# A change to a kernel

A Trainium2 kernel in raw Bass. Each change is traced through the code before it is run; then its result is given, and at the end why.

## The inputs

From the reference program:

~~~python
D_MODEL = 2048
BATCH = 1
SEQ = 512
DEPTH = 1
DEC_BATCH = 1
DEC_SEQ = 32
PAST_LEN = 128
CHUNK = 64
Q_BLOCK = 128
EPS = 1e-6
NEG_INF = -1e30
N_MOD = 6
MLA_HEADS = 8
QK_NOPE = 128
QK_ROPE = 64
V_HEAD = 128
KV_LORA = 512
ROPE_THETA = 10000.0
FOX_HEADS = 8
FOX_HEAD_DIM = 128
FORGET_BIAS_INIT = 2.0
PEER_HEADS = 8
N_KEYS = 128
N_EXPERTS = N_KEYS * N_KEYS
PEER_QDIM = 256
PEER_TOPK = 16
PEER_BLOCK = 128
MLA_Q_COLS = MLA_HEADS * (QK_NOPE + QK_ROPE)
FOX_COLS = FOX_HEADS * FOX_HEAD_DIM
SPLIT_0 = MLA_Q_COLS
SPLIT_1 = SPLIT_0 + KV_LORA
SPLIT_2 = SPLIT_1 + QK_ROPE
SPLIT_3 = SPLIT_2 + 3 * FOX_COLS
SPLIT_4 = SPLIT_3 + FOX_HEADS
SPLIT_5 = SPLIT_4 + D_MODEL
IN_COLS = SPLIT_5 + D_MODEL
kernel_name = "mla_fox_peer_streaming_encoder_step"
_drawn_inputs = setup_inputs
def setup_inputs(seed: int = 0) -> dict:
    key = jax.random.key(seed)
    ks = jax.random.split(key, 32)
    nrm = lambda k, shape, sc: jax.random.normal(k, shape, jnp.float32) * sc
    d = D_MODEL
    return {
        'x_prompt': nrm(ks[0], (BATCH, SEQ, d), 1.0),
        'x_sample': nrm(ks[1], (DEC_BATCH, DEC_SEQ, d), 1.0),
        'c_prompt': nrm(ks[2], (BATCH, d), 1.0),
        'c_sample': nrm(ks[3], (DEC_BATCH, d), 1.0),
        'cache_mla_latent': nrm(ks[4], (DEPTH, DEC_BATCH, PAST_LEN, KV_LORA), 1.0),
        'cache_mla_krope': nrm(ks[5], (DEPTH, DEC_BATCH, PAST_LEN, QK_ROPE), 1.0),
        'cache_fox_k': nrm(ks[6], (DEPTH, DEC_BATCH, PAST_LEN, FOX_HEADS, FOX_HEAD_DIM), 1.0),
        'cache_fox_v': nrm(ks[7], (DEPTH, DEC_BATCH, PAST_LEN, FOX_HEADS, FOX_HEAD_DIM), 1.0),
        'cache_fox_logf': jax.nn.log_sigmoid(nrm(ks[8], (DEPTH, DEC_BATCH, PAST_LEN, FOX_HEADS), 1.0) + FORGET_BIAS_INIT),
        'w_ada': nrm(ks[9], (DEPTH, d, N_MOD * d), 0.5 * d ** -0.5),
        'b_ada': nrm(ks[10], (DEPTH, N_MOD * d), 0.02),
        'norm1_g': 1.0 + nrm(ks[11], (DEPTH, d), 0.02),
        'w_in': nrm(ks[12], (DEPTH, d, IN_COLS), d ** -0.5),
        'fox_fbias': FORGET_BIAS_INIT + nrm(ks[13], (DEPTH, FOX_HEADS), 0.5),
        'kv_norm_g': 1.0 + nrm(ks[14], (DEPTH, KV_LORA), 0.02),
        'w_ukv': nrm(ks[15], (DEPTH, KV_LORA, MLA_HEADS * (QK_NOPE + V_HEAD)), KV_LORA ** -0.5),
        'w_o_mla': nrm(ks[16], (DEPTH, MLA_HEADS * V_HEAD, d), (MLA_HEADS * V_HEAD) ** -0.5),
        'w_o_fox': nrm(ks[17], (DEPTH, FOX_COLS, d), FOX_COLS ** -0.5),
        'w_out': nrm(ks[18], (DEPTH, d, d), d ** -0.5),
        'norm2_g': 1.0 + nrm(ks[19], (DEPTH, d), 0.02),
        'peer_wq': nrm(ks[20], (DEPTH, d, PEER_HEADS * PEER_QDIM), d ** -0.5),
        'peer_keys1': nrm(ks[21], (DEPTH, N_KEYS, PEER_QDIM // 2), (PEER_QDIM // 2) ** -0.5),
        'peer_keys2': nrm(ks[22], (DEPTH, N_KEYS, PEER_QDIM // 2), (PEER_QDIM // 2) ** -0.5),
        'peer_u': nrm(ks[23], (DEPTH, N_EXPERTS, d), d ** -0.5),
        'peer_v': nrm(ks[24], (DEPTH, N_EXPERTS, d), 1.0),
        'final_g': 1.0 + nrm(ks[25], (d,), 0.02),
    }
def setup_inputs(seed=0):
    import zlib
    import numpy as np
    out = dict(_drawn_inputs(seed))
    spreads = {}
    factors = {'cache_mla_krope': 2.912,
     'cache_fox_logf': 20.399,
     'norm1_g': 2.987,
     'kv_norm_g': 2.995,
     'final_g': 7.396,
     'norm2_g': 2.872}
    for name, (base, spread) in spreads.items():
        noise = np.random.default_rng([zlib.crc32(name.encode()), seed]).standard_normal(out[name].shape)
        drawn = base * np.exp(spread * noise) if base else spread * noise
        out[name] = __import__('jax').numpy.asarray(drawn.astype(out[name].dtype))
    for name, factor in factors.items():
        out[name] = (out[name] * factor).astype(out[name].dtype)
    return out
~~~

## The kernel

This version passes the check below. Parts that the changes do not touch are left out, as marked.

~~~python
import numpy as np
import concourse.bass as bass
from concourse import mybir
from contextlib import ExitStack
D, TP, TS, PAST = 2048, 512, 32, 128
T = TP + TS
P = 128
KC = D // P
NH, HD, ROPE, LORA = 8, 128, 64, 512
NKEY = T + PAST
QT = TP // P
NT = QT + 1
HALF = T // 2
KHALF = NKEY // 2
CHUNK = 64
EPS = 1e-6
NEG = -1e30
SC_MLA = float(HD + ROPE) ** -0.5
SC_FOX = float(HD) ** -0.5
PH, NK, TOPK = 8, 128, 16
SLOTS = PH * TOPK
RING = 4
FB = 8
GR = 4
N_MOD = 6 * KC
ADA_A = 2 * KC
CKV, KRF, FOXV, MLAV = 4, 1, 8, 2
B_CKV = ADA_A
B_KRF = B_CKV + CKV
B_MLAV = B_KRF + KRF
B_MLA = B_MLAV + MLAV
B_FOXV = B_MLA + 4 * NH
B_FOX = B_FOXV + FOXV
B_MERGE = B_FOX + 4 * NH
B_OUT = B_MERGE + 4 * KC
B_WQ = B_OUT + 2 * KC
B_UT = B_WQ + KC
DN = 3
TD = DN * P
NB = B_UT + NK * NK // P
S_AT = [(2, 0), (3, 0), (2, 128), (4, 0), (3, 256)]
S_W = [128 * (t + 1) for t in range(QT)] + [TS + PAST]
P_AT = [0, 128, 384, 768, 1280]
P_W = P_AT[-1] + S_W[-1]
PT_AT = [0, 512, 896, 1152]
PT_S = 1280
PT_W = PT_S + 2 * TS
def rows(t):
    return P if t < QT else TS
def const_layout():
    names = [("ident", P), ("stack", P), ("band", TP), ("mask_mla", P), ("mask_fox", P), ("iota", TOPK),
             ("cos", T), ("sin", T), ("ones", P), ("token", NT)]
    at, out = 0, {}
    for n, w in names:
        out[n] = (at, w)
        at += w
    return out, at
def build(nc, wstream, x_t, c_t, c_rows, b_ada, g1, g2, kvg, final_g, fbias, lat_cache, kr_cache, kf_cache, vf_cache,
          logf_cache, keys, peer_u, peer_v, aug_ones, consts, outs):
    F32, U32 = mybir.dt.float32, mybir.dt.uint32
    ACT, ALU, AX = mybir.ActivationFunctionType, mybir.AluOpType, mybir.AxisListType
    (y_p, y_s, lat_p, kr_p, kf_p, vf_p, lf_p, lat_s, kr_s, kf_s, vf_s, lf_s) = outs
    clay, cw = const_layout()
    aug_q_dram = nc.dram_tensor("aug_q", (NH, 2, T), F32).ap()
    dots_dram = nc.dram_tensor("dots_dram", (NK * NK, TD), F32).ap()
    aug_k_dram = nc.dram_tensor("aug_k", (NH, 2, NKEY), F32).ap()
    with ExitStack() as ctx:
        def sb(name, shape, dt=F32):
            return ctx.enter_context(nc.sbuf_tensor(name, shape, dt))
        def sem(name):
            return ctx.enter_context(nc.semaphore(name))
        ring = sb("ring", [P, RING, D])
        hreg = sb("hreg", [P, KC, T])
        oreg = sb("oreg", [P, KC, T])
        CW_A = 6 * NH * HD
# ... lines 76 to 83 left out
        arena = sb("arena", [P, arena_w])
        def area(name, w, p=P):
            return arena[0:p, offs[name]:offs[name] + w]
# ... lines 87 to 100 left out
        ktok = area("ktok", NT * HD).rearrange("p (t d) -> p t d", t=NT)
        merged = arena[:, 0:KC * T].rearrange("p (k t) -> p k t", k=KC)
        sg = arena[:, KC * T:KC * T + 4 * HALF].rearrange("p (n t) -> p n t", n=4)
        vring = arena[:, 0:GR * D].rearrange("p (r n) -> p r n", r=GR)
        g2b = arena[:, 4 * D:5 * D]
        h2_tok = [arena[:, 5 * D:6 * D], arena[:, 6 * D:7 * D]]
        accs = [arena[:, (7 - n % 2) * D:(8 - n % 2) * D] for n in range(QT)] + [arena[:, 5 * D:6 * D]]
        sq_junk = ring[:, 0, :]
        roff = [0]
        def route(w, pat, dt=None, **kw):
            x = arena[:, roff[0]:roff[0] + w]
            roff[0] += w
            assert roff[0] <= GR * D
            return (x if dt is None else x.bitcast(dt)).rearrange(pat, **kw)
        NL, NC = 2 * NT, TOPK * TOPK
# ... lines 116 to 130 left out
        late = sb("late", [P, 2 * D])
# ... lines 132 to 135 left out
        cn = {n: cst[:, a:a + w] for n, (a, w) in clay.items()}
# ... lines 137 to 153 left out
        dots = sb("dots", [P, FB])
        idx8 = sb("idx8", [P, 4, GR], U32)
# ... lines 156 to 160 left out
        NS = TP * SLOTS // P + TS * SLOTS // P
        SL = NT * SLOTS
        experts = late[:, D:D + SL].bitcast(U32)
        at_dot = late[:, D + SL:D + 2 * SL].bitcast(U32)
        gates = late[:, D + 2 * SL:D + 3 * SL]
        gsum = sb("gsum", [P, NT * PH])
        wts = sb("wts", [P, NS])
        pb = [ctx.enter_context(nc.psum_tensor(f"pb{i}", [P, 512], F32)) for i in range(8)]
# ... lines 169 to 198 left out
        mg_ps, sig_ok = sem("mg_ps"), sem("sig_ok")
        mg_free = [sem(f"mg_free{b}") for b in range(2)]
        x2_ok = sem("x2_ok")
        q_ok, sc_ps, sc_ok = sem("q_ok"), sem("sc_ps"), sem("sc_ok")
        rt_used = sem("rt_used")
        smx_in, smx_ok, route_ok = sem("smx_in"), sem("smx_ok"), sem("route_ok")
        g_in = [sem(f"g_in{r}") for r in range(GR)]
        g_used = [sem(f"g_used{r}") for r in range(GR)]
        a_ps = sem("a_ps")
        a_free = [sem(f"a_free{j}") for j in range(4)]
        a_st = [sem(f"a_st{j}") for j in range(2)]
        ss_in = [sem(f"ss_in{j}") for j in range(2)]
        ss_free = [sem(f"ss_free{j}") for j in range(2)]
        idx_ok = [sem("idx_row_ok"), sem("idx_dot_ok")]
        s_clear = sem("s_clear")
        pool_on, dve_on = sem("pool_on"), sem("dve_on")
        ht_ps, ht_ok = sem("ht_ps"), sem("ht_ok")
        dot_ok, gelu_ok, wt_ok = sem("dot_ok"), sem("gelu_ok"), sem("wt_ok")
        g2_ps, g2_ok, sum_ps = sem("g2_ps"), sem("g2_ok"), sem("sum_ps")
        acc_ok, acc_free, x2t_ps, y_pre, y_ss, y_rs, y_ok, y_out, y_rs2 = (
            sem("acc_ok"), sem("acc_free"), sem("x2t_ps"), sem("y_pre"), sem("y_ss"), sem("y_rs"), sem("y_ok"), [sem(f"y_out{j}") for j in range(2)], sem("y_rs2"))
        block = ctx.enter_context(nc.Block())
        UB_MLA = 2
        UB_FOX = UB_MLA + 6 * NH
        UB_OUT = UB_FOX + 4 * NH
        UB_WQ = UB_OUT + 2 * KC
        AD_A = KC // 2
        NSMALL = 7
        A_PARTS = ((0, ADA_A // 4 - 2), (ADA_A // 4 - 2, ADA_A // 4))
        ORDER = [QT - 1] + list(range(DN)) + [QT]
        D0, D1 = 2, 17
        AHEAD = SLOTS // FB // 4
        CH = FB * AHEAD
        NCH = SLOTS // CH
        TRIP, TRIP_S = SLOTS // FB, TS * SLOTS // P // FB
        @block.sync
        def _(sp):
            with sp.Fori(0, NB // RING) as i:
                for r in range(RING):
                    sp.wait_ge(w_used[r], i + 1)
                    sp.dma_start(ring[:, r, :], wstream[i * RING + r]).then_inc(w_in[r], 16)
            for b in range(NB // RING * RING, NB):
                sp.wait_ge(w_used[b % RING], b // RING + 1)
                sp.dma_start(ring[:, b % RING, :], wstream[b]).then_inc(w_in[b % RING], 16)
        @block.tensor
        def _(pe):
            def mm(out, lhsT, rhs, start=True, stop=True):
                return nc.tensor.matmul(out, lhsT, rhs, start=start, stop=stop)
            def tr(out, in_):
                p = in_.shape[0]
                return nc.tensor.transpose(out, in_, ident[0:p, 0:p])
            def blk(base, j, i=0, per=4):
                b = base + j
                pe.wait_ge(w_in[b % RING], 16 * (b // RING + 1) + 16 * (per // RING) * i)
                return b % RING
            def used(ins, slot):
                ins.then_inc(w_used[slot], 1)
            def ada_row(base, j, i, ps):
                s = blk(base, j, i)
                for k in range(KC):
                    last = mm(ps, cT[:, k, :], ring[:, s, k * P:(k + 1) * P], k == 0, k == KC - 1)
                last.then_inc(ada_ok, 1)
                pe.drain().then_inc(w_used[s], 1)
            def ada_cols(n, blocks, batch, ps):
                pe.wait_ge(row_ok, blocks)
                pe.wait_ge(col_ok, batch)
                for j in range(n):
                    last = mm(ps[:, 2 * j:2 * j + 2], mrow[:, j, :], ident[0:2, 0:2])
                last.then_inc(col_ps, 1)
            def sumsq():
                for hf in range(2):
                    mm(pb[hf][:, 0:HALF], cn["ones"], rstd[:, hf * HALF:(hf + 1) * HALF]).then_inc(ssq_ok, 1)
# ... lines 271 to 280 left out
            def token_major(base, nblk, bank0, tiles, lhs, kper, first):
                for c in range(nblk):
                    s = blk(base, c)
                    for kk in range(kper):
                        k = c * kper + kk
                        if base == B_CKV:
                            pe.wait_ge(h_ok, k + 1)
                        for t in tiles:
                            m = rows(t) if t < 5 else P
                            last = mm(pb[bank0 + t][0:m, :], lhs(k, t), ring[:, s, kk * 512:(kk + 1) * 512],
                                      k == 0, k == nblk * kper - 1)
                    used(last, s)
            def h_tile(k, t):
                return hreg[:, k, t * P:t * P + rows(t)]
# ... lines 295 to 324 left out
            def lat_tile(k, t):
                a = t * P if t < 5 else T
                return latT[:, k, a:a + (rows(t) if t < 5 else P)]
# ... lines 328 to 339 left out
            def project(s, lhs, m, src, width, unit0, i, per, ready=False):
                for hf in range(2):
                    u = unit0 + hf
                    pe.wait_ge(proj_free[hf], u // 2 + (per // 2) * i)
                    for k in range(src.shape[1]):
                        if ready and hf == 0:
                            pe.wait_ge(h_ok, KC + k + 1)
                        last = mm(pb[hf][0:m, 0:width], lhs(k), src[:, k, hf * width:(hf + 1) * width],
                                  k == 0, k == src.shape[1] - 1)
                    last.then_inc(proj, 1)
                return last
            def scores_mla(g):
                pe.wait_ge(rope_ok, 2 + 2 * (g + 1))
                pe.wait_ge(proj_free[1], UB_MLA // 2 + 3 * (g + 1))
                pe.wait_ge(proj_free[0], UB_MLA // 2 + 3 * (g + 1))
                for t in range(NT):
                    m, (b, c) = rows(t), S_AT[t]
                    q = slice(t * P, t * P + m)
                    ks = slice(0, S_W[t]) if t < QT else slice(TP, NKEY)
                    mm(pb[b][0:m, c:c + S_W[t]], qn[:, q], kn[:, ks], True, False)
                    last = mm(pb[b][0:m, c:c + S_W[t]], qr[:, q], krT[:, ks], False, True)
                last.then_inc(s_ok, 1)
# ... lines 362 to 380 left out
                def pt(bank, col, kt):
                    for t in range(kt, QT):
                        last = tr(pb[bank][:, col + (t - kt) * P:col + (t - kt + 1) * P],
                                  prob[:, P_AT[t] + kt * P:P_AT[t] + (kt + 1) * P])
                    return last
# ... lines 386 to 401 left out
            def proj_mla(i):
                s = blk(B_MLA, 2, i)
                last = project(s, lambda k: ring[:, s, k * P:(k + 1) * P], P, hreg, HALF, UB_MLA, i, 6)
                pe.drain().then_inc(w_used[s], 1)
                s2 = blk(B_MLA, 3, i)
                project(s2, lambda k: ring[:, s2, k * ROPE:(k + 1) * ROPE], ROPE, hreg, HALF, UB_MLA + 2, i, 6)
                project(s2, lambda k: ring[:, s2, KC * ROPE + k * P:KC * ROPE + (k + 1) * P], P, latT, KHALF, UB_MLA + 4, i, 6)
                pe.drain().then_inc(w_used[s2], 1)
# ... lines 410 to 426 left out
            def proj_fox(i):
                s = blk(B_FOX, 2, i)
                project(s, lambda k: ring[:, s, k * P:(k + 1) * P], P, hreg, HALF, UB_FOX, i, 4)
                pe.drain().then_inc(w_used[s], 1)
                s2 = blk(B_FOX, 3, i)
                project(s2, lambda k: ring[:, s2, k * P:(k + 1) * P], P, hreg, HALF, UB_FOX + 2, i, 4)
                pe.drain().then_inc(w_used[s2], 1)
            def keys_out(h):
                pe.wait_ge(o_ok, NH + h + 1)
                for t in range(NT):
                    m = rows(t)
                    o = pb[5][0:m, t * P:(t + 1) * P] if t < QT else pb[6][0:m, 0:P]
                    last = tr(o, kn[:, t * P:t * P + m])
                last.then_inc(kt_ps, 1)
# ... lines 441 to 456 left out
                def unit(hf, q, s, off, src, k0, n):
                    for k in range(n):
                        last = mm(pb[4 * hf + q][:, 0:HALF], ring[:, s, off + k * P:off + (k + 1) * P],
                                  src[:, k0 + k, hf * HALF:(hf + 1) * HALF], k == 0, k == n - 1)
                    return last
# ... lines 462 to 499 left out
            def gate2_rows(g):
                for k in range(KC):
                    c = 4 + k // 4
                    last = mm(pb[c][:, (k % 4) * P:(k % 4 + 1) * P],
                              mod[:, 5 * KC + k, g:g + 1].to_broadcast([P, P]), ident)
                last.then_inc(g2_ps, 1)
            def tokens_of(src, t, m, s):
                for k in range(KC):
                    last = tr(pb[4 + k // 4][0:m, (k % 4) * P:(k % 4 + 1) * P], src[:, k, t * P:t * P + m])
                last.then_inc(s, 1)
            def dense(t0, t1):
                with pe.Fori(t0, t1) as i:
                    for j in range(4):
                        s = blk(B_UT, j, i)
                        pe.wait_ge(a_free[j], i + 1)
                        for k in range(KC):
                            last = mm(pb[j][:, 0:TD], ring[:, s, k * P:(k + 1) * P], hreg[:, k, 0:TD], k == 0, k == KC - 1)
                        last.then_inc(a_ps, 1)
                        pe.drain().then_inc(w_used[s], 1)
# ... lines 519 to 527 left out
            pe.wait_ge(ht_ok, 2)
            tokens_of(oreg, QT - 1, P, x2t_ps)
            dense(D0 + 1, NK // 4)
            for n, t in enumerate(ORDER):
                if n == 0:
                    continue
                pe.wait_ge(acc_free, n)
                if t == QT:
                    gate2_rows(1)
                    pe.wait_ge(g2_ok, 2)
                tokens_of(oreg, t, rows(t), x2t_ps)
            pe.wait_ge(acc_ok, 1)
            for c in range(4):
                last = mm(pb[c][0:TS, :], cn["stack"][:, 0:TS], accs[NT - 1][:, c * 512:(c + 1) * 512])
            last.then_inc(sum_ps, 1)
        @block.scalar
        def _(act):
            def a(out, in_, fn=ACT.Copy, **kw):
                return nc.scalar.activation(out, in_, fn, **kw)
            act.dma_start(cT[:, :, :], c_t).then_inc(c_in, 16)
            act.dma_start(cst[:, :], consts).then_inc(cst_in, 16)
# ... lines 549 to 551 left out
            def root(n):
                act.wait_ge(var_ok, n + 1)
                a(rstd[:, :], rstd[:, :], ACT.Sqrt).then_inc(rstd_ok, 1)
            def norm(n, scale0):
                with act.Fori(0, KC) as k:
                    act.wait_ge(hn_ok, n * KC + k + 1)
                    act.wait_ge(cf_ok, n + 1)
                    for g, cols in enumerate((slice(0, TP), slice(TP, T))):
                        a(hreg[:, k, cols], hreg[:, k, cols], ACT.Identity, scale=cf[:, k, g:g + 1],
                          bias=mod[:, scale0 + k, g:g + 1]).then_inc(*((h_ok, 1) if g else (h_half, 1)))
            def copy_rows(n, blocks, batch, src):
                act.wait_ge(col_ps, batch)
                for j in range(n):
                    act.wait_ge(ada_ok, blocks - n + j + 1 if len(src) > 1 else blocks)
                    a(mrow[:, j, :], src[j] if len(src) > 1 else src[0][:, j * P:(j + 1) * P]).then_inc(row_ok, 1)
            def rows_trip(i):
                copy_rows(4, 4 * i + 4, i + 1, [pb[2 + j][0:2, 0:P] for j in range(4)])
# ... lines 569 to 590 left out
            def rope_copy(bank, unit, kf, u):
                act.wait_ge(proj, u)
                act.wait_ge(rope_ok, kf)
                a(rope_x, pb[bank][0:ROPE, 0:HALF])
                a(rope_r[0:32, :], pb[bank][32:64, 0:HALF])
                a(rope_r[32:64, :], pb[bank][0:32, 0:HALF])
                return act.drain()
# ... lines 598 to 626 left out
            def softmax_exp(g, scale):
                act.wait_ge(mx_ok, g + 1)
                for t in range(NT):
                    m, (b, c) = rows(t), S_AT[t]
                    a(prob[0:m, P_AT[t]:P_AT[t] + S_W[t]], pb[b][0:m, c:c + S_W[t]], ACT.Exp,
                      bias=stat[0:m, 2, t:t + 1], scale=scale, accum_out=stat[0:m, 3, t:t + 1])
                act.drain().then_inc(exp_ok, 1)
            def copy_pt(g):
                act.wait_ge(pt_ps, 3 * g + 1)
                act.wait_ge(pv_ok, g + 1)
                act.wait_ge(aug_st, 64)
                a(probT[:, 0:512], pb[5][:, :]).then_inc(pt_ok, 1)
                act.wait_ge(pt_ps, 3 * g + 2)
                a(probT[:, PT_AT[1]:PT_AT[1] + 384], pb[6][:, 0:384])
                a(probT[:, PT_AT[3]:PT_AT[3] + 128], pb[6][:, 384:512]).then_inc(pt_ok, 1)
                act.wait_ge(pt_ps, 3 * g + 3)
                a(probT[:, PT_AT[2]:PT_AT[2] + 256], pb[5][:, 0:256])
                a(probT[0:TS, PT_S:PT_S + TS], pb[5][0:TS, 256:256 + TS])
                a(probT[:, PT_S + TS:PT_S + 2 * TS], pb[5][:, 256 + TS:256 + 2 * TS]).then_inc(pt_ok, 1)
            def copy_o(g):
                act.wait_ge(pv_ok, g + 2)
                a(oreg[:, bass.ds(g, 1), 0:TP], pb[7][:, :].rearrange("p (o t) -> p o t", o=1))
                a(oreg[:, bass.ds(g, 1), TP:T], pb[5][:, 440:440 + TS].rearrange("p (o t) -> p o t", o=1))
                act.drain().then_inc(o_ok, 1)
            def evict_mla(i):
                act.wait_ge(s_ok, i)
                for hf in range(2):
                    act.wait_ge(proj, UB_MLA + hf + 1 + 6 * i)
                    a(qn[:, hf * HALF:(hf + 1) * HALF], pb[hf][:, 0:HALF]).then_inc(proj_free[hf], 1)
                for hf in range(2):
                    rope_copy(hf, 0, 2 + 2 * i + hf, UB_MLA + 2 + hf + 1 + 6 * i)
                    act.drain().then_inc(proj_free[hf], 1)
                    act.drain().then_inc(rope_in, 1)
                for hf in range(2):
                    act.wait_ge(proj, UB_MLA + 4 + hf + 1 + 6 * i)
                    a(kn[:, hf * KHALF:(hf + 1) * KHALF], pb[hf][:, 0:KHALF]).then_inc(proj_free[hf], 1)
# ... lines 663 to 677 left out
            def evict_fox(i):
                act.wait_ge(s_ok, NH + i)
                act.wait_ge(kt_ps, i)
                for hf in range(2):
                    act.wait_ge(proj, UB_FOX + hf + 1 + 4 * i)
                    a(qn[:, hf * HALF:(hf + 1) * HALF], pb[hf][:, 0:HALF], scale=SC_FOX).then_inc(proj_free[hf], 1)
                for hf in range(2):
                    act.wait_ge(proj, UB_FOX + 2 + hf + 1 + 4 * i)
                    a(kn[:, hf * HALF:(hf + 1) * HALF], pb[hf][:, 0:HALF]).then_inc(proj_free[hf], 1)
            def copy_keys(i):
                act.wait_ge(kt_ps, i + 1)
                act.wait_ge(kt_out, 32 * i)
                act.wait_ge(out_s, 16 * 4)
                a(ktok[:, 0:QT, :], pb[5][:, :].rearrange("p (t d) -> p t d", t=QT))
                a(ktok[0:TS, QT, :], pb[6][0:TS, 0:P])
                act.drain().then_inc(kt_ok, 1)
# ... lines 694 to 721 left out
            with act.Fori(0, KC // 4) as i:
                for j in range(4):
# ... lines 724 to 732 left out
                    act.drain().then_inc(sc_ok, 1)
            def dense_out(i, first=False):
                for j in range(4):
                    act.wait_ge(a_ps, 4 * i + j + 1)
                    if not first or j >= 2:
                        act.wait_ge(a_st[j % 2], 32 * i + 16 * (j // 2))
                    a(stage[:, j % 2, :], pb[j][:, 0:TD]).then_inc(a_free[j], 1)
                    act.wait_ge(a_free[j], i + 2)
                    act.dma_start(dots_dram[bass.ds(P * (4 * i + j), P), :], stage[:, j % 2, :]).then_inc(a_st[j % 2], 16)
            def to_sbuf(dst, banks, m):
                for c in range(4):
                    a(dst[0:m, c * 512:(c + 1) * 512], pb[banks + c][0:m, :])
            act.wait_ge(g2_ps, 1)
            to_sbuf(g2b, 4, P)
            act.drain().then_inc(g2_ok, 1)
            dense_out(0, True)
            act.wait_ge(ht_ps, 1)
            to_sbuf(h2_tok[0], 4, P)
            act.drain().then_inc(ht_ok, 1)
            with act.Fori(1, D0) as i:
                dense_out(i)
            act.wait_ge(ht_ps, 2)
            for g in range(4):
                for c in range(4):
                    a(h2_tok[1][32 * g:32 * g + TS, c * 512:(c + 1) * 512], pb[4 + c][0:TS, :])
            act.drain().then_inc(ht_ok, 1)
            act.wait_ge(smx_in, 1)
            a(gates[:, :], gates[:, :], ACT.Exp).then_inc(smx_ok, 1)
            with act.Fori(D0, D1) as i:
                dense_out(i)
            def gelu(n, c0, w):
                act.wait_ge(dot_ok, n + 1)
                a(wts[:, c0:c0 + w], wts[:, c0:c0 + w], ACT.Gelu).then_inc(gelu_ok, 1)
            gelu(0, (QT - 1) * SLOTS, SLOTS)
            gelu(1, QT * SLOTS, TS)
            with act.Fori(D1, NK // 4) as i:
                dense_out(i)
            def dots_in(c):
                with act.Fori(c * CH // FB, (c + 1) * CH // FB) as i:
                    for lap in range(2):
                        act.wait_ge(ss_in[lap], 16 * GR * (i + 1))
                        a(wts[:, bass.ds(FB * i + GR * lap, GR)], got[:, lap, :]).then_inc(ss_free[lap], 1)
                act.drain().then_inc(dot_ok, 1)
                gelu(2 + c, c * CH, CH)
            def finish(n, t):
                m = rows(t)
                act.wait_ge(y_pre, n + 1)
                a(sq_junk[0:m, :], accs[n][0:m, :], ACT.Square, accum_out=stat[0:m, 0, t:t + 1])
                act.drain().then_inc(y_ss, 1)
                act.wait_ge(y_rs, n + 1)
                a(stat[0:m, 1, t:t + 1], stat[0:m, 1, t:t + 1], ACT.Sqrt).then_inc(y_rs2, 1)
                act.wait_ge(y_ok, n + 1)
                dst = y_p[0, t * P:(t + 1) * P, :] if t < QT else y_s[0, :, :]
                act.dma_start(dst, accs[n][0:m, :]).then_inc(y_out[n % 2], 16)
            dots_in(0)
            for n, t in enumerate(ORDER):
                for c in range(NCH * t + 1, NCH * (t + 1) + 1):
                    if 1 <= n <= DN and c < NCH * DN:
                        dots_in(c)
                if t == QT:
                    act.wait_ge(g2_ps, 2)
                    act.wait_ge(y_ok, NT - 1)
                    to_sbuf(g2b, 4, P)
                    act.drain().then_inc(g2_ok, 1)
                finish(n, t)
            act.wait_ge(y_out[0], 16 * ((NT + 1) // 2))
            act.wait_ge(y_out[1], 16 * (NT // 2))
        @block.vector
        def _(dve):
            v = nc.vector
            def mod_out(n, batch, idx, ps):
                dve.wait_ge(col_ps, batch + 2)
                v.tensor_tensor(mod[:, bass.ds(idx, n), :], ps.rearrange("p (n g) -> p n g", g=2),
                                bad[:, bass.ds(idx, n)].rearrange("p (n o) -> p n o", o=1).to_broadcast([P, n, 2]),
                                ALU.add).then_inc(col_ok, 1)
            def mod_blocks(base, js, i, idx):
                for q, j in enumerate(js):
                    b = base + j
                    sl = b % RING
                    dve.wait_ge(w_in[sl], 16 * (b // RING + 1) + 16 * i)
                    for c in range(4):
                        cc = slice(c * 512, (c + 1) * 512)
# ... lines 815 to 817 left out
                    v.tensor_tensor_reduce(out=ring[:, sl, :], in0=ring[:, sl, :], in1=crow[:, 1, :], scale=1.0, scalar=0.0,
                                           op0=ALU.mult, op1=ALU.add, accum_out=msum[:, q, 1:2]).then_inc(w_used[sl], 1)
                dve.drain()
                n = len(js)
# ... lines 822 to 826 left out
            def norm(n):
                for hf in range(2):
                    dve.wait_ge(ssq_ok, 2 * n + hf + 1)
                    v.tensor_scalar(rstd[:, hf * HALF:(hf + 1) * HALF], pb[hf][:, 0:HALF], 1.0 / D, EPS, ALU.mult, ALU.add)
                dve.drain()
                v.reciprocal(rstd[:, :], rstd[:, :])
                dve.drain().then_inc(var_ok, 1)
            def scaled(n):
                dve.wait_ge(rstd_ok, n + 1)
                with dve.Fori(0, KC) as k:
                    v.tensor_tensor(hreg[:, bass.ds(k, 1), :].rearrange("p o t -> p (o t)"),
                                    oreg[:, bass.ds(k, 1), :].rearrange("p o t -> p (o t)"), rstd[:, :], ALU.mult).then_inc(hn_ok, 1)
            def coefs(g, scale0):
                v.tensor_scalar(cf[:, :, :], mod[:, scale0:scale0 + KC, :], 1.0, None, ALU.add)
                dve.drain()
                v.tensor_tensor(cf[:, :, :], cf[:, :, :], g[:, :].rearrange("p (k o) -> p k o", o=1).to_broadcast([P, KC, 2]), ALU.mult)
                dve.drain().then_inc(cf_ok, 1)
# ... lines 844 to 846 left out
            def squares(k):
                dve.wait_ge(x_in[k], 16)
                v.tensor_tensor(hreg[:, 4 * k:4 * k + 4, :], oreg[:, 4 * k:4 * k + 4, :], oreg[:, 4 * k:4 * k + 4, :], ALU.mult)
# ... lines 850 to 874 left out
            def rotate(dst, hf, n):
                dve.wait_ge(rope_in, n)
                cols = slice(hf * HALF, (hf + 1) * HALF)
                v.tensor_tensor(rope_x, rope_x, cn["cos"][0:ROPE, cols], ALU.mult)
                v.tensor_tensor(rope_r, rope_r, cn["sin"][0:ROPE, cols], ALU.mult)
                dve.drain()
                v.tensor_tensor(dst[:, cols], rope_x, rope_r, ALU.add)
                dve.drain().then_inc(rope_ok, 1)
# ... lines 883 to 929 left out
            def divide(g):
                dve.wait_ge(exp_ok, g + 1)
                v.reciprocal(stat[:, 3, :], stat[:, 3, :])
                dve.drain()
                for t in range(NT):
                    m = rows(t)
                    pr = prob[0:m, P_AT[t]:P_AT[t] + S_W[t]]
                    v.tensor_scalar(pr, pr, stat[0:m, 3, t:t + 1], None, ALU.mult)
                dve.drain().then_inc(prob_ok, 1)
# ... lines 939 to 1008 left out
            with dve.Fori(0, PH // 2) as i:
                for b in range(2):
# ... lines 1011 to 1047 left out
                    dve.drain()
            dve.drain().then_inc(smx_in, 1)
            dve.wait_ge(smx_ok, 1)
            g16 = gates[:, :].rearrange("p (h k) -> p h k", k=TOPK)
            v.reduce_sum(gsum[:, :], g16, AX.X)
# ... lines 1053 to 1061 left out
            dve.drain().then_inc(route_ok, 1)
            def dot_products(n, t, q0, trips, off):
                dve.wait_ge(ht_ok, n + 1)
                with dve.Fori(q0, q0 + trips) as i:
                    for e in range(FB):
                        r, lap = e % GR, e // GR
                        dve.wait_ge(g_in[r], 32 * i + 16 * (lap + 1))
                        v.tensor_tensor_reduce(out=vring[:, r, :], in0=vring[:, r, :], in1=h2_tok[n], scale=1.0, scalar=0.0,
                                               op0=ALU.mult, op1=ALU.add, accum_out=dots[:, e:e + 1]).then_inc(g_used[r], 1)
                    dve.drain()
                    v.tensor_copy(wts[:, bass.ds(FB * (i + off), FB)], dots[:, :])
                    dve.drain()
                dve.drain().then_inc(dot_ok, 1)
            def weights(n, c0, w):
                dve.wait_ge(gelu_ok, n + 1)
                v.tensor_tensor(wts[:, c0:c0 + w], wts[:, c0:c0 + w], gates[:, c0:c0 + w], ALU.mult)
                dve.drain()
            def clear(n):
                if 2 <= n < QT:
                    dve.wait_ge(y_out[n % 2], 16 * (n // 2))
                v.memset(accs[n], 0.0)
                dve.drain()
            def values(n, q0, trips, off):
                acc = accs[n]
                with dve.Fori(q0, q0 + trips) as i:
                    for e in range(FB):
                        r, lap = e % GR, e // GR
                        dve.wait_ge(g_in[r], 32 * i + 16 * (lap + 1))
                        v.scalar_tensor_tensor(acc, vring[:, r, :], wts[:, bass.ds(FB * (i + off) + e, 1)], acc, ALU.mult, ALU.add)
                        dve.drain().then_inc(g_used[r], 1)
            def finish(n, t):
                dve.wait_ge(fg_in, 16)
                m = rows(t)
                y = accs[n]
                dve.wait_ge(x2t_ps, n + 1)
                if t == QT:
                    dve.drain().then_inc(acc_ok, 1)
                    dve.wait_ge(sum_ps, 1)
                    dve.wait_ge(g2_ok, 2)
                    for c in range(4):
                        cc = slice(c * 512, (c + 1) * 512)
                        v.tensor_tensor(y[0:m, cc], pb[c][0:m, :], g2b[0:m, cc], ALU.mult)
                else:
                    v.tensor_tensor(y[0:m, :], y[0:m, :], g2b[0:m, :], ALU.mult)
                dve.drain()
                for c in range(4):
                    cc = slice(c * 512, (c + 1) * 512)
                    v.tensor_tensor(y[0:m, cc], y[0:m, cc], pb[4 + c][0:m, :], ALU.add)
                dve.drain().then_inc(acc_free, 1)
                dve.drain().then_inc(y_pre, 1)
                dve.wait_ge(y_ss, n + 1)
                st = stat[0:m, 1, t:t + 1]
                v.tensor_scalar(st, stat[0:m, 0, t:t + 1], 1.0 / D, EPS, ALU.mult, ALU.add)
                dve.drain()
                v.reciprocal(st, st)
                dve.drain().then_inc(y_rs, 1)
                dve.wait_ge(y_rs2, n + 1)
                v.scalar_tensor_tensor(y[0:m, :], y[0:m, :], st, fgb[0:m, :], ALU.mult, ALU.mult).then_inc(y_ok, 1)
            late = (QT - 1) * TRIP
            dot_products(0, QT - 1, 0, TRIP, late)
            dot_products(1, QT, TRIP, TRIP_S, late)
            weights(0, (QT - 1) * SLOTS, SLOTS)
            q, h = TRIP + TRIP_S, TRIP - AHEAD
            clear(0)
            values(0, q, h, late - q)
            weights(1, QT * SLOTS, TS)
            clear(NT - 1)
            values(NT - 1, q + h, TRIP_S, late + TRIP - q - h)
            values(0, q + h + TRIP_S, AHEAD, late - q - TRIP_S)
            finish(0, QT - 1)
            q += TRIP + TRIP_S
            for n in range(1, 1 + DN):
                clear(n)
                for c in range(NCH * (n - 1), NCH * n):
                    weights(2 + c, c * CH, CH)
                    values(n, q, AHEAD, c * AHEAD - q)
                    q += AHEAD
                finish(n, n - 1)
            finish(NT - 1, QT)
        @block.gpsimd
        def _(pool):
            g = nc.gpsimd
            pool.sem_inc(rt_used, 2)
            for s in w_used + mg_free + g_used + a_free + ss_free + [sc_ok, col_ps, col_ok, o_ok, pv_ok]:
                pool.sem_inc(s, 1)
# ... lines 1147 to 1160 left out
            def head_values(gh, h):
                pool.wait_ge(pv_ok, gh + 1)
                for t in range(6):
                    m = rows(t) if t < 5 else P
                    g.tensor_copy(vh[0:m, t, :], v_tok[0:m, t, bass.ds(h * HD, HD)])
                pool.drain().then_inc(vh_ok, 1)
# ... lines 1167 to 1179 left out
            with pool.Fori(0, NH) as i:
                pool.wait_ge(s_ok, NH + i)
                pool.sem_inc(pool_on, 1)
                pool.dma_start(aug_q, aug_q_dram[bass.ds(i, 1)].rearrange("o r t -> (o r) t")).then_inc(aug_in, 16)
                pool.dma_start(aug_k, aug_k_dram[bass.ds(i, 1)].rearrange("o r t -> (o r) t")).then_inc(aug_in, 16)
                head_values(NH + i, i)
                pool.wait_ge(kt_ok, i + 1)
                pool.sem_inc(pool_on, 1)
                pool.dma_start(kfp_o[:, :, bass.ds(i, 1), :].rearrange("p t o d -> p t (o d)"), ktok[:, 0:QT, :]).then_inc(kt_out, 16)
                pool.dma_start(kf_s[0, 0, :, bass.ds(i, 1), :].rearrange("s o d -> s (o d)"), ktok[0:TS, QT, :]).then_inc(kt_out, 16)
            pool.wait_ge(route_ok, 1)
            def index(src, c, place, s, n, free=None):
                idx = idx8[:, place, :]
                if free is not None:
                    pool.wait_ge(*free)
                    pool.sem_inc(pool_on, 1)
                g.tensor_copy(idx, src[:, bass.ds(c, GR)]).then_inc(s, 1)
                pool.wait_ge(s, n)
                pool.sem_inc(pool_on, 1)
                return idx
            def gather_row(table, idx, r, n):
                pool.wait_ge(g_used[r], n)
                pool.sem_inc(pool_on, 1)
                g.indirect_dma_start(out=vring[:, r, :], out_offset=None, in_=table,
                                     in_offset=bass.IndirectOffsetOnAxis(ap=idx[:, r:r + 1], axis=0)).then_inc(g_in[r], 16)
            def gather_dot(idx, lap, r):
                g.indirect_dma_start(out=got[:, lap, r:r + 1], out_offset=None, in_=dots_dram.rearrange("e (t o) -> (e t) o", o=1),
                                     in_offset=bass.IndirectOffsetOnAxis(ap=idx[:, r:r + 1], axis=0)).then_inc(ss_in[lap], 16)
            def gathers(table, q, off, dots=()):
                for lap in range(2):
                    rows_ = index(experts, FB * (q + off) + GR * lap, lap, idx_ok[0], 2 * q + lap + 1)
                    share = [(i, l2) for i in dots for l2 in range(2)]
                    share = share[len(dots) * lap:len(dots) * (lap + 1)]
                    at = [(index(at_dot, FB * i + GR * l2, 2 + l2, idx_ok[1], 2 * i + l2 + 1, (ss_free[l2], i + 1)), l2)
                          for i, l2 in share]
                    for r in range(GR):
                        gather_row(table, rows_, r, 2 * q + lap + 1)
                        for idx, l2 in at:
                            gather_dot(idx, l2, r)
            late = (QT - 1) * TRIP
            with pool.Fori(0, TRIP + TRIP_S) as q:
                gathers(peer_u, q, late)
            q0 = TRIP + TRIP_S
# ... lines 1223 to 1226 left out
                gathers(peer_v, q, late + TRIP - q1)
            for j in range(2):
                pool.wait_ge(a_st[j], 16 * NK // 2)
            q1 += TRIP_S
            with pool.Fori(0, AHEAD) as i:
                gathers(peer_v, i + q1, late - q0 - TRIP_S, [i])
            q0 += TRIP + TRIP_S
            with pool.Fori(0, DN * TRIP - AHEAD) as i:
                gathers(peer_v, i + q0, -q0, [i + AHEAD])
            with pool.Fori(DN * TRIP - AHEAD, DN * TRIP) as i:
                gathers(peer_v, i + q0, -q0)
            pool.wait_ge(out_s, 64)
            pool.wait_ge(v_out, 32)
            pool.wait_ge(kt_out, 32 * NH)
            pool.wait_ge(lat_out, 32)
def kernel(**inp):
    import concourse.bacc as bacc
    from concourse.bass_utils import run_bass_kernel_spmd
    x = {k: np.ascontiguousarray(v) for k, v in inp.items()}
    def feat(a):
        return np.ascontiguousarray(a.T.reshape(-1, P, a.shape[0]).transpose(1, 0, 2))
    def cols(v):
        return np.ascontiguousarray(v.reshape(-1, P).T)
    def block(w):
        return w.reshape(-1, P, w.shape[1]).transpose(1, 0, 2).reshape(P, -1)
    def pad(*parts):
        b = np.zeros((P, D), np.float32)
        at = 0
        for p_ in parts:
            b[:, at:at + p_.shape[1]] = p_
            at += p_.shape[1]
        return b
# ... lines 1259 to 1266 left out
    def ada(n):
        return block(w_ada[:, n * P:(n + 1) * P])
    def ada_t(n):
        return w_ada[:, n * P:(n + 1) * P].T
    stream = np.empty((NB, P, D), np.float32)
    n = [0]
    def put(b):
        stream[n[0]] = b
        n[0] += 1
# ... lines 1276 to 1315 left out
    def const(name, a):
        cst[:a.shape[0], lay[name][0]:lay[name][0] + a.shape[1]] = a
# ... lines 1318 to 1358 left out
    args = {k: nc.dram_tensor(k, a.shape, f32, kind="ExternalInput").ap() for k, a in arrays.items()}
    outs = [nc.dram_tensor(f"out{j}", s, f32, kind="ExternalOutput").ap() for j, s in enumerate(shapes)]
# ... lines 1361 to 1364 left out
~~~

## The check

Each version is built for the chip and then run in the instruction-level simulator with its race detector on. The run must end, and the outputs must be finite and agree with the reference within bounds. A version can fail by a data race, a semaphore race, a deadlock, NaN or inf, wrong values, a read of memory that it has not written, or a refusal by the build. The simulator fills memory that was never written with NaN and refuses most reads of bytes that still belong to an earlier tile.

## Change 1, to the kernel above

~~~diff
--- before.py
+++ after.py
@@ -104,8 +104,12 @@
         vring = arena[:, 0:GR * D].rearrange("p (r n) -> p r n", r=GR)
         g2b = arena[:, 4 * D:5 * D]
         h2_tok = [arena[:, 5 * D:6 * D], arena[:, 6 * D:7 * D]]
-        accs = [arena[:, (7 - n % 2) * D:(8 - n % 2) * D] for n in range(QT)] + [arena[:, 5 * D:6 * D]]
-        sq_junk = ring[:, 0, :]
+        ACC = [0, 2, 1, 0, 1]
+        accs = [arena[:, (7 - j) * D:(8 - j) * D] for j in ACC]
+        h_flat = hreg.rearrange("p k t -> p (k t)")
+        sq_junk = h_flat[:, 0:D]
+        g2b_s = h_flat[:, D:2 * D]
+        deep = [vring[:, r, :] for r in range(GR)] + [ring[:, r, :] for r in range(RING)]
         roff = [0]
         def route(w, pat, dt=None, **kw):
             x = arena[:, roff[0]:roff[0] + w]
@@ -202,8 +206,8 @@
         q_ok, sc_ps, sc_ok = sem("q_ok"), sem("sc_ps"), sem("sc_ok")
         rt_used = sem("rt_used")
         smx_in, smx_ok, route_ok = sem("smx_in"), sem("smx_ok"), sem("route_ok")
-        g_in = [sem(f"g_in{r}") for r in range(GR)]
-        g_used = [sem(f"g_used{r}") for r in range(GR)]
+        g_in = [sem(f"g_in{r}") for r in range(FB)]
+        g_used = [sem(f"g_used{r}") for r in range(FB)]
         a_ps = sem("a_ps")
         a_free = [sem(f"a_free{j}") for j in range(4)]
         a_st = [sem(f"a_st{j}") for j in range(2)]
@@ -216,7 +220,7 @@
         dot_ok, gelu_ok, wt_ok = sem("dot_ok"), sem("gelu_ok"), sem("wt_ok")
         g2_ps, g2_ok, sum_ps = sem("g2_ps"), sem("g2_ok"), sem("sum_ps")
         acc_ok, acc_free, x2t_ps, y_pre, y_ss, y_rs, y_ok, y_out, y_rs2 = (
-            sem("acc_ok"), sem("acc_free"), sem("x2t_ps"), sem("y_pre"), sem("y_ss"), sem("y_rs"), sem("y_ok"), [sem(f"y_out{j}") for j in range(2)], sem("y_rs2"))
+            sem("acc_ok"), sem("acc_free"), sem("x2t_ps"), sem("y_pre"), sem("y_ss"), sem("y_rs"), sem("y_ok"), [sem(f"y_out{j}") for j in range(3)], sem("y_rs2"))
         block = ctx.enter_context(nc.Block())
         UB_MLA = 2
         UB_FOX = UB_MLA + 6 * NH
@@ -225,12 +229,17 @@
         AD_A = KC // 2
         NSMALL = 7
         A_PARTS = ((0, ADA_A // 4 - 2), (ADA_A // 4 - 2, ADA_A // 4))
-        ORDER = [QT - 1] + list(range(DN)) + [QT]
+        ORDER = [QT - 1, QT] + list(range(DN))
         D0, D1 = 2, 17
         AHEAD = SLOTS // FB // 4
         CH = FB * AHEAD
         NCH = SLOTS // CH
         TRIP, TRIP_S = SLOTS // FB, TS * SLOTS // P // FB
+        SHALLOW = 2 * (TRIP + TRIP_S)
+        def landed_deep(r, i):
+            return 16 * i + (32 * SHALLOW if r < GR else 0) + 16
+        def free_deep(r, i):
+            return i + (2 * SHALLOW if r < GR else 0) + 1
         @block.sync
         def _(sp):
             with sp.Fori(0, NB // RING) as i:
@@ -536,10 +545,11 @@
                     gate2_rows(1)
                     pe.wait_ge(g2_ok, 2)
                 tokens_of(oreg, t, rows(t), x2t_ps)
-            pe.wait_ge(acc_ok, 1)
-            for c in range(4):
-                last = mm(pb[c][0:TS, :], cn["stack"][:, 0:TS], accs[NT - 1][:, c * 512:(c + 1) * 512])
-            last.then_inc(sum_ps, 1)
+                if t == QT:
+                    pe.wait_ge(acc_ok, 1)
+                    for c in range(4):
+                        last = mm(pb[c][0:TS, :], cn["stack"][:, 0:TS], accs[n][:, c * 512:(c + 1) * 512])
+                    last.then_inc(sum_ps, 1)
         @block.scalar
         def _(act):
             def a(out, in_, fn=ACT.Copy, **kw):
@@ -783,20 +793,19 @@
                 a(stat[0:m, 1, t:t + 1], stat[0:m, 1, t:t + 1], ACT.Sqrt).then_inc(y_rs2, 1)
                 act.wait_ge(y_ok, n + 1)
                 dst = y_p[0, t * P:(t + 1) * P, :] if t < QT else y_s[0, :, :]
-                act.dma_start(dst, accs[n][0:m, :]).then_inc(y_out[n % 2], 16)
+                act.dma_start(dst, accs[n][0:m, :]).then_inc(y_out[ACC[n]], 16)
             dots_in(0)
             for n, t in enumerate(ORDER):
                 for c in range(NCH * t + 1, NCH * (t + 1) + 1):
-                    if 1 <= n <= DN and c < NCH * DN:
+                    if t < DN and c < NCH * DN:
                         dots_in(c)
                 if t == QT:
                     act.wait_ge(g2_ps, 2)
-                    act.wait_ge(y_ok, NT - 1)
-                    to_sbuf(g2b, 4, P)
+                    to_sbuf(g2b_s, 4, P)
                     act.drain().then_inc(g2_ok, 1)
                 finish(n, t)
-            act.wait_ge(y_out[0], 16 * ((NT + 1) // 2))
-            act.wait_ge(y_out[1], 16 * (NT // 2))
+            for j in range(3):
+                act.wait_ge(y_out[j], 16 * ACC.count(j))
         @block.vector
         def _(dve):
             v = nc.vector
@@ -1077,17 +1086,17 @@
                 v.tensor_tensor(wts[:, c0:c0 + w], wts[:, c0:c0 + w], gates[:, c0:c0 + w], ALU.mult)
                 dve.drain()
             def clear(n):
-                if 2 <= n < QT:
-                    dve.wait_ge(y_out[n % 2], 16 * (n // 2))
+                if n > 2:
+                    dve.wait_ge(y_out[ACC[n]], 16)
                 v.memset(accs[n], 0.0)
                 dve.drain()
-            def values(n, q0, trips, off):
+            def values(n, q0, trips, off, is_deep=False):
                 acc = accs[n]
                 with dve.Fori(q0, q0 + trips) as i:
                     for e in range(FB):
-                        r, lap = e % GR, e // GR
-                        dve.wait_ge(g_in[r], 32 * i + 16 * (lap + 1))
-                        v.scalar_tensor_tensor(acc, vring[:, r, :], wts[:, bass.ds(FB * (i + off) + e, 1)], acc, ALU.mult, ALU.add)
+                        r, lap = (e, 0) if is_deep else (e % GR, e // GR)
+                        dve.wait_ge(g_in[r], landed_deep(r, i) if is_deep else 32 * i + 16 * (lap + 1))
+                        v.scalar_tensor_tensor(acc, deep[r], wts[:, bass.ds(FB * (i + off) + e, 1)], acc, ALU.mult, ALU.add)
                         dve.drain().then_inc(g_used[r], 1)
             def finish(n, t):
                 dve.wait_ge(fg_in, 16)
@@ -1100,7 +1109,7 @@
                     dve.wait_ge(g2_ok, 2)
                     for c in range(4):
                         cc = slice(c * 512, (c + 1) * 512)
-                        v.tensor_tensor(y[0:m, cc], pb[c][0:m, :], g2b[0:m, cc], ALU.mult)
+                        v.tensor_tensor(y[0:m, cc], pb[c][0:m, :], g2b_s[0:m, cc], ALU.mult)
                 else:
                     v.tensor_tensor(y[0:m, :], y[0:m, :], g2b[0:m, :], ALU.mult)
                 dve.drain()
@@ -1125,19 +1134,17 @@
             clear(0)
             values(0, q, h, late - q)
             weights(1, QT * SLOTS, TS)
-            clear(NT - 1)
-            values(NT - 1, q + h, TRIP_S, late + TRIP - q - h)
+            clear(1)
+            values(1, q + h, TRIP_S, late + TRIP - q - h)
             values(0, q + h + TRIP_S, AHEAD, late - q - TRIP_S)
             finish(0, QT - 1)
-            q += TRIP + TRIP_S
-            for n in range(1, 1 + DN):
-                clear(n)
-                for c in range(NCH * (n - 1), NCH * n):
+            finish(1, QT)
+            for t in range(DN):
+                clear(2 + t)
+                for c in range(NCH * t, NCH * (t + 1)):
                     weights(2 + c, c * CH, CH)
-                    values(n, q, AHEAD, c * AHEAD - q)
-                    q += AHEAD
-                finish(n, n - 1)
-            finish(NT - 1, QT)
+                    values(2 + t, c * AHEAD, AHEAD, 0, True)
+                finish(2 + t, t)
         @block.gpsimd
         def _(pool):
             g = nc.gpsimd
@@ -1197,23 +1204,26 @@
                 pool.wait_ge(s, n)
                 pool.sem_inc(pool_on, 1)
                 return idx
-            def gather_row(table, idx, r, n):
-                pool.wait_ge(g_used[r], n)
+            def gather_row(table, idx, r, place, n):
+                pool.wait_ge(g_used[place], n)
                 pool.sem_inc(pool_on, 1)
-                g.indirect_dma_start(out=vring[:, r, :], out_offset=None, in_=table,
-                                     in_offset=bass.IndirectOffsetOnAxis(ap=idx[:, r:r + 1], axis=0)).then_inc(g_in[r], 16)
+                g.indirect_dma_start(out=deep[place], out_offset=None, in_=table,
+                                     in_offset=bass.IndirectOffsetOnAxis(ap=idx[:, r:r + 1], axis=0)).then_inc(g_in[place], 16)
             def gather_dot(idx, lap, r):
                 g.indirect_dma_start(out=got[:, lap, r:r + 1], out_offset=None, in_=dots_dram.rearrange("e (t o) -> (e t) o", o=1),
                                      in_offset=bass.IndirectOffsetOnAxis(ap=idx[:, r:r + 1], axis=0)).then_inc(ss_in[lap], 16)
-            def gathers(table, q, off, dots=()):
+            def gathers(table, q, off, dots=(), is_deep=False):
                 for lap in range(2):
-                    rows_ = index(experts, FB * (q + off) + GR * lap, lap, idx_ok[0], 2 * q + lap + 1)
+                    rows_ = index(experts, FB * (q + off) + GR * lap, lap, idx_ok[0], 2 * (q + (SHALLOW if is_deep else 0)) + lap + 1)
                     share = [(i, l2) for i in dots for l2 in range(2)]
                     share = share[len(dots) * lap:len(dots) * (lap + 1)]
                     at = [(index(at_dot, FB * i + GR * l2, 2 + l2, idx_ok[1], 2 * i + l2 + 1, (ss_free[l2], i + 1)), l2)
                           for i, l2 in share]
                     for r in range(GR):
-                        gather_row(table, rows_, r, 2 * q + lap + 1)
+                        if is_deep:
+                            gather_row(table, rows_, r, GR * lap + r, free_deep(GR * lap + r, q))
+                        else:
+                            gather_row(table, rows_, r, r, 2 * q + lap + 1)
                         for idx, l2 in at:
                             gather_dot(idx, l2, r)
             late = (QT - 1) * TRIP
@@ -1230,11 +1240,10 @@
             q1 += TRIP_S
             with pool.Fori(0, AHEAD) as i:
                 gathers(peer_v, i + q1, late - q0 - TRIP_S, [i])
-            q0 += TRIP + TRIP_S
             with pool.Fori(0, DN * TRIP - AHEAD) as i:
-                gathers(peer_v, i + q0, -q0, [i + AHEAD])
+                gathers(peer_v, i, 0, [i + AHEAD], True)
             with pool.Fori(DN * TRIP - AHEAD, DN * TRIP) as i:
-                gathers(peer_v, i + q0, -q0)
+                gathers(peer_v, i, 0, (), True)
             pool.wait_ge(out_s, 64)
             pool.wait_ge(v_out, 32)
             pool.wait_ge(kt_out, 32 * NH)
~~~

### Trace

1. The hunks in order.
 - Buffers: `accs` follows `ACC = [0, 2, 1, 0, 1]`. `sq_junk` and a new `g2b_s` lie in `hreg`. `deep` lists four `vring` rows and four `ring` rows.
 - Semaphores: `g_in` and `g_used` grow from 4 to 8 each, `y_out` from 2 to 3.
 - Constants: `ORDER` is 3, 4, 0, 1, 2. `SHALLOW`, `landed_deep` and `free_deep` are new.
 - Tensor: the `stack` matmuls into pb[0..3] move into the loop.
 - Scalar: the `dots_in` condition, `g2b_s`, and the `y_out` index and closing waits.
 - Vector: `clear`, `values`, the sample finish, and the order of tiles.
 - Pool: `gather_row` takes a place, `gathers` takes `is_deep`, and the last two loops start at zero. `idx8` keeps four places.

2. Constants. TRIP = 128/8 = 16, TRIP_S = 32*128/128/8 = 4, AHEAD = 4, NCH = 4, so SHALLOW = 40. The shallow phase has 20 trips over `peer_u` and 20 over `peer_v`. Each shallow trip uses each of places 0..3 twice.

3. Do the counters carry over? After 40 trips `g_in[0]` is 32*40 = 1280. `landed_deep(0, 0)` is 1296, one more gather. `g_used[0]` is 1 + 80 = 81, and `free_deep(0, 0)` is 81. For place 4, landed is 16 and free is 1, which is the initial `pool.sem_inc(s, 1)` over all of `g_used`. At i = 20, place 4 wants 336 landed and 21 free, after 20 uses plus one. At i = 47, place 0 wants 16*47 + 1280 + 16 = 2048, exactly its total. `idx_ok[0]` wants 2*(q + 40) + lap + 1, so 81 and 82 at q = 0. All agree.

4. Do the columns match? The deep gather reads `experts` at `FB * q + GR * lap`; DVE reads `wts` at `FB * i + e`, with i running over `c * AHEAD` to `c * AHEAD + 3`. Place e = GR*lap + r on both sides, so the columns correspond.

5. Is `ring` free when place 4 is first gathered? Pool waits `a_st[j]` for 16*NK//2 = 1024, which is 64 stores on each of two semaphores. ACT issues each store after its `a_ps` wait, so every dense matmul has read its block. SP writes no block after NB, and `sq_junk` has left `ring`. This closes.

6. Is `hreg` free for ACT? ACT passes `act.wait_ge(a_ps, 4 * i + j + 1)` up to i = 31, j = 3, before `finish(0, ...)`. The later `tokens_of` calls read `oreg`. The two areas end at column 4096 of KC*T = 8704 and are disjoint. The rearrangement keeps contiguous columns.

7. The accumulators. n = 1 takes 5D:6D, `h2_tok[0]`, after both `dot_products`. n = 2 takes 6D:7D, `h2_tok[1]`, also finished on DVE. n = 3 reuses area 0 after `y_out[0]` reaches 16 from n = 0; n = 4 reuses area 1 after `y_out[1]` reaches 16 from n = 2. The closing counts are 32, 32 and 16. Each second store is issued only after its `clear` wait passed, through `y_ok`.

8. The moved PSUM work. At n = 1 PE waits `acc_free` 1, writes pb[4..7] with gate rows, waits `g2_ok` 2, then writes tokens. `g2_ok` 2 comes from ACT after every dense copy, so pb[0..3] are free as well. The `stack` matmuls wait `acc_ok`, and DVE waits `sum_ps` before it overwrites `accs[1]`. At n = 2 PE waits `acc_free` 2, from the end of the sample's pb[4..7] reads. n = 3 and 4 wait 3 and 4. The prompt's `g2b` is untouched.

9. Can the new order deadlock? ACT runs dots chunk 0, finishes 0 and 1, then chunks 1..4 before finish 2. Chunk 4 covers dot trips 16..19, issued in Pool trips 12..15. Pool trip 15 needs the rows of trip 14 consumed, which needs weights chunk 3; ACT makes that before chunk 4. Pool trip 17 waits for dot trip 20, consumed after finish 2, and DVE needs no row of trip 17 for finish 2. No cycle appears.

10. Who protects the row indices in `idx8`? `index` does `g.tensor_copy(idx, src[:, bass.ds(c, GR)])` into place `lap`, with `free=None` for rows. The gathers then read `idx[:, r:r + 1]`. The wait on `idx_ok[0]` orders copy before gather. What orders a gather's index read before the next copy into that place?

11. Shallow case, trip q. Lap 0 copies place 0 and issues four gathers. Lap 1 waits `g_used[r]` for 2q + 2, so DVE has consumed all four lap-0 gathers and they have ended. Only then does trip q+1 rewrite place 0. Lap 1's indices are protected likewise by lap 0 of trip q+1. The order depended on both laps sharing four data slots.

12. Deep case. At q = 0, lap 0 gathers into places 0..3 after `g_used[0..3]` reach 81, reading `idx8[:, 0, :]`. Lap 1 waits `g_used[4..7]` for 1, already met by the initial increment. Trip 1, lap 0 then immediately copies new indices into `idx8[:, 0, :]`. No wait between names `g_in[0..3]`, or `g_used[0..3]` at 82. The first such wait, `free_deep(0, 1)` = 82, stands in `gather_row`, after the copy.

13. Could the dot waits cover it? Trip 0 waits `ss_free[0]` and `ss_free[1]` for 5, which reports dot gathers of trips up to 3. Those are earlier, different DMAs. The waits of trip 1 come after the row copy. A middle trip q = 20 waits in lap 1 only for trip 19's places 4..7; at trip 21 the gathers of trip 20 into places 0..3 may be pending. DVE consumes trip 19 whole before trip 20, so that wait says nothing of trip 20. The final four trips have no dot waits at all.

14. Does Pool's issue order close this? The gathers are asynchronous and signal through `g_in`. The Trainium skill's GPSIMD reference says consecutive Pool instructions are not a barrier between Q7 cores, and its DMA page puts SWDGE descriptor generation on a pair of them. Another core can therefore write its partitions' new indices while that pair is still reading the old ones. `pool_on` is incremented by Pool itself and waits for no gather. Nothing printed orders read before write.

15. Remaining places. Data slots are protected by `g_used`, and `at_dot` indices keep the `ss_free` wait before the copy. The semaphore total cannot be formed from the printed lines. `scalar_tensor_tensor` takes `ring` rows in SBUF from partition 0, which is legal.

16. The one fault is the write-after-read on `idx8[:, 0:2, :]`, from deep trip 1 onward. It is missing on every schedule, ahead of any wrong row that could follow. Doubt remains because a detector might count the index read as finished at issue. The forecast is a data race, while the counters, banks and accumulators should hold.

Verdict before the run: it fails with a data race (chance of passing: 33 in 100).

### Result

The version failed with a data race.

~~~text
RaceCondition: Single-core race (core 0)
WRITE(idx8) without proper synchronization with prior op READ(idx8) that updates g_in0 to 1296, but this WRITE only waited on g_in0 >= 1280.
Prior Instruction I-6585 :  PL DMACopy out=[dt.float32@arena_set:[[16384, 128], [1, 2048]]] in=[dt.float32@peer_v_set:[[2048, 16384], [1, 2048]], dt.uint32@idx8_set:[[16, 128], [1, 1]], R[Pool_last_index_6583]] queue=qPoolDynamic mode=Copy oob_is_err=True cce_op=AluOpType.bypass single_packet=False ant_dge_precooked=False  update:S[g_in0]+=16
Current Instruction I-6541 :  PL TensorCopy out=[dt.uint32@idx8_set:[[16, 128], [1, 4]]] in=[dt.uint32@late_set:R[Pool_tmp_6548][[4096, 128], [1, 4]]]  update:S[idx_row_ok]++1
~~~

## Trying a fix

Steps 12 to 16 found this fault. READ(idx8) is a row gather that takes `g_in0` to 1296, the value of `landed_deep(0, 0)`, so it is deep trip 0. The TensorCopy updating `idx_row_ok` had seen only 1280, the shallow phase's total.

~~~diff
--- before.py
+++ after.py
@@ -1215,4 +1215,8 @@
             def gathers(table, q, off, dots=(), is_deep=False):
                 for lap in range(2):
+                    if is_deep:
+                        for r in range(GR):
+                            pool.wait_ge(g_used[GR * lap + r], free_deep(GR * lap + r, q))
+                            pool.sem_inc(pool_on, 1)
                     rows_ = index(experts, FB * (q + off) + GR * lap, lap, idx_ok[0], 2 * (q + (SHALLOW if is_deep else 0)) + lap + 1)
                     share = [(i, l2) for i in dots for l2 in range(2)]
~~~

Before each deep copy Pool waits until DVE has consumed the four rows whose gathers read that index place. At q = 0, lap 0 waits 81 on `g_used[0..3]`, which also covers both places' last shallow readers. The same waits already stood in `gather_row` before the lap's last dot gather, so no new cycle should form. The extra `pool_on` increments carry a small risk. A fault hidden in the reordered finishes is the larger doubt. Chance of passing: 80 in 100.

The patched version passed the check.

The pass confirms the patch. It is a cure; the patched version was not run on a chip. At q = 0 lap 1 the new waits are met by the initial increment, and lap 0's 81 does the work. A landing wait on `g_in` would have sufficed. Given up is the overlap in which place 0 was gathered into while DVE still used places 1..3. The waits left in `gather_row` are already met when deep.

## Why change 1 failed

The rule is that the index read stays open until the gather is known complete, here by its `g_in` increment having been waited for, directly or through DVE's `g_used`. It comes from the message. In the passing kernel both laps used places 0..3, so the other lap's `g_used` waits stood between a gather and the rewrite of its indices.

Chip harm is unclear. The lap-1 copy and `pool.wait_ge(s, n)` complete on all eight cores before the rewrite, and the Trainium skill's DMA page puts descriptor generation on Q7 cores, so the index read is likely over by then; that is inferred, not measured.

The trace in hindsight. Step 12 decided it: 81 at trip 0, no intervening wait for those gathers, 82 only after the copy.

Step 14 is false in "Another core can therefore write its partitions' new indices while that pair is still reading the old ones": between them stands the lap-1 `tensor_copy` with `pool.wait_ge(s, n)`, whose completion needs every core past its share of the lap-0 gathers. Step 13 is false in "waits in lap 1 only for trip 19's places 4..7": trip 20 lap 1 also waits `ss_free[1]` >= 25 and `idx_ok`.

The first result settles step 16's doubt: the checker does not end the index read at issue. The pass of the patched version bears out the counters, banks and accumulators of steps 3 to 9 as far as the check goes. Step 2's `peer_v` trip count rested partly on left-out lines. Step 1 is false in "the last two loops start at zero": the last one runs from `DN * TRIP - AHEAD` = 44; what changed is that the offset `q0` is gone from both.

To carry over. When gathers are spread over more data slots, check that a wait for each gather's landing, or for the use of its row, still comes before the rewrite of the index buffer that the gather read, since that buffer may have been protected only by slot reuse.
